# A change to a kernel

A Trainium2 kernel in raw Bass. Each change is traced through the code before it is run; then its result is given, and at the end why.

## The inputs

From the reference program:

~~~python
D_MODEL = 2048
BATCH = 1
SEQ = 512
DEPTH = 1
HEAD_DIM = 64
N_HEADS_A = 16
N_HEADS_B = 16
N_KV_B = 2
REP_B = N_HEADS_B // N_KV_B
D_A = N_HEADS_A * HEAD_DIM
D_B = N_HEADS_B * HEAD_DIM
D_KV_B = N_KV_B * HEAD_DIM
D_MIX = D_A + D_B
IN_COLS = 3 * D_A + D_B + 2 * D_KV_B
N_ALIBI = N_HEADS_A + N_HEADS_B
DILATED_CFG = ((128, 1), (512, 4), (2048, 16))
SWA_WINDOW = 128
BLK = 128
D_FF = -(-(8 * D_MODEL) // (3 * 256)) * 256
EPS = 1e-6
kernel_name = "hybrid_dilated_swa_sink_alibi"
_drawn_inputs = setup_inputs
def setup_inputs(seed: int = 0) -> dict:
    key = jax.random.key(seed)
    ks = jax.random.split(key, 12)
    f32 = jnp.float32
    x = jax.random.normal(ks[0], (BATCH, SEQ, D_MODEL), f32)
    attn_norm = 1.0 + 0.05 * jax.random.normal(ks[1], (DEPTH, D_MODEL), f32)
    w_in = jax.random.normal(ks[2], (DEPTH, D_MODEL, IN_COLS), f32) * D_MODEL ** -0.5
    sinks = 0.5 * jax.random.normal(ks[3], (DEPTH, N_HEADS_B), f32)
    out_norm_a = 1.0 + 0.05 * jax.random.normal(ks[4], (DEPTH, D_A), f32)
    out_norm_b = 1.0 + 0.05 * jax.random.normal(ks[5], (DEPTH, D_B), f32)
    w_out = jax.random.normal(ks[6], (DEPTH, D_MIX, D_MODEL), f32) * D_MIX ** -0.5
    ffn_norm = 1.0 + 0.05 * jax.random.normal(ks[7], (DEPTH, D_MODEL), f32)
    w_gate = jax.random.normal(ks[8], (DEPTH, D_MODEL, D_FF), f32) * D_MODEL ** -0.5
    w_up = jax.random.normal(ks[9], (DEPTH, D_MODEL, D_FF), f32) * D_MODEL ** -0.5
    w_down = jax.random.normal(ks[10], (DEPTH, D_FF, D_MODEL), f32) * D_FF ** -0.5
    final_norm = 1.0 + 0.05 * jax.random.normal(ks[11], (D_MODEL,), f32)
    return {"x": x, "attn_norm": attn_norm, "w_in": w_in, "sinks": sinks,
            "out_norm_a": out_norm_a, "out_norm_b": out_norm_b, "w_out": w_out,
            "ffn_norm": ffn_norm, "w_gate": w_gate, "w_up": w_up, "w_down": w_down,
            "final_norm": final_norm}
def setup_inputs(seed=0):
    import zlib
    import numpy as np
    out = dict(_drawn_inputs(seed))
    spreads = {}
    factors = {}
    for name, (base, spread) in spreads.items():
        noise = np.random.default_rng([zlib.crc32(name.encode()), seed]).standard_normal(out[name].shape)
        drawn = base * np.exp(spread * noise) if base else spread * noise
        out[name] = __import__('jax').numpy.asarray(drawn.astype(out[name].dtype))
    for name, factor in factors.items():
        out[name] = (out[name] * factor).astype(out[name].dtype)
    return out
~~~

## The kernel

This version passes the check below. Parts that the changes do not touch are left out, as marked.

~~~python
import numpy as np
import concourse.bass as bass
from concourse import mybir
from concourse.alu_op_type import AluOpType as ALU
ACT = mybir.ActivationFunctionType
AX_X = mybir.AxisListType.X
F32 = mybir.dt.float32
F32R = mybir.dt.float32r
BYTES = 4
P = 128
SEQ = 512
D = 2048
# ... lines 13 to 17 left out
FF = 5632
EPS = 1e-6
NT = SEQ // P
KD = D // P
NC = D // SEQ
# ... lines 23 to 31 left out
U_OUT = U_PAIR + 16 * PAIRS
U_DOWN = U_OUT + 64
TILES = FF // P
# ... lines 35 to 41 left out
DOUBLES = KD // 4
QUAD = 7
HALF = SEQ // 2
RING_T = 3
ALL_T = DOUBLES * TILES
FIRST = [(0, 0), (0, 1), (0, 2), (1, 0), (1, 1), (0, 3), (1, 2), (1, 3)]
LOOP_G = 6
BANK_Q, BANK_K, BANK_V = 0, 1, 4
BANK_S = (2, 3)
BANK_PT, BANK_O = 5, 7
BANK_G = (0, 4, 6, 1)
BANK_X = (2, 3, 5, 7)
BANK_SET = (BANK_G, BANK_X)
START_SPLITS = ([(0, 0), (0, 1)], [(0, 2)], [(0, 3), (1, 0)], [(1, 1)])
FIRST_SQ = 4 * (NC - 1)
LAST = [(t, n) for n in range(NC) for t in (0, 1)] + [(t, n) for t in (2, 3) for n in range(NC)]
# ... lines 58 to 63 stand in the diff
E_A = {b: (e, k0) for b, _, _, k0, _, e in S_A}
E_B = {b: (e, k0) for b, _, _, k0, _, e in S_B}
PT_A = [[(0, (0, 1, 2, 3), 0)], [(1, (1, 2, 3), 0), (3, (3,), 384)], [(2, (2, 3), 0)]]
PT_B = [[(0, (0, 1), 0), (1, (1, 2), 256)], [(2, (2, 3), 0), (3, (3,), 256)]]
ROUNDS = 10
HEAD = [("A", 0, 0), ("A", 1, 3), ("B", 0, 6), ("B", 1, 8)]
def build(nc, x, attn_norm, w_in, sinks, out_norm_a, out_norm_b, w_out, ffn_norm,
          w_gate, w_up, w_down, final_norm, c_dist, c_lnm, c_band, c_slope, c_ident, x_mid, gu_mid, out):
    spot = [(nc.sbuf_base + 63) // 64 * 64]
    def sb(name, shape, dt=F32, at=None):
        place = spot[0] if at is None else at
        size = int(np.prod(shape[1:])) * BYTES
        t = nc.alloc_sbuf_tensor_at(name, shape, dt, offset=place)
        if at is None:
            spot[0] = place + (size + 31) // 32 * 32
        assert place + size <= nc.sbuf_usable_end, name
        ends[name] = place + size
        return t
# ... lines 82 to 101 left out
    place_x = spot[0]
# ... lines 103 to 107 left out
    place_g = spot[0]
# ... lines 109 to 134 left out
    T_SIZE, RAW_SIZE, S_SIZE = 14336, 9216, 7168
    place_t1 = place_x + 8192
    place_raw1, place_raw0 = place_t1 + T_SIZE, place_t1 + T_SIZE + RAW_SIZE
    place_s = place_raw0 + RAW_SIZE
    place_act2 = place_att
    place_s4 = place_att + 16384
    place_t0 = place_s4 + 2 * T_SIZE
    place_ez = place_t0 + T_SIZE
    x_mix = [sb(f"x_mix{n}", [P, NT, SEQ], at=place_x + 8192 * ((n + 1) % NC)) for n in range(NC)]
    y_a = sb("y_a", [P, NT, D], at=place_y)
# ... lines 145 to 164 stand in the diff
    down_lo = sb("down_lo", [P, CHUNK, SEQ], F32R, at=place_s + 16384)
    x_res = sb("x_res", [P, NT, D], at=place_s + 32768)
    g_fin = sb("g_fin", [P, D], at=place_att)
    o_fin = sb("o_fin", [P, NC, SEQ], at=place_att + 8192)
    last_hi = sb("last_hi", [P, 12, SEQ], F32R, at=place_att + 16384)
    last_lo = sb("last_lo", [P, 12, SEQ], F32R, at=place_att + 40960)
    bank = [nc.alloc_psum_tensor(f"bank{i}", [P, 512], F32) for i in range(8)]
    def sem(name):
        return nc.alloc_semaphore(name)
    raw_loaded = [sem(f"raw_loaded{i}") for i in range(RING)]
    w_hi_done, w_lo_done, w_used = sem("w_hi_done"), sem("w_lo_done"), sem("w_used")
    x_loaded = [sem(f"x_loaded{i}") for i in range(2 * NC)]
    x_again = [sem(f"x_again{i}") for i in range(NC)]
    consts_loaded, ident_loaded, ones_done, gains_loaded = sem("consts_loaded"), sem("ident_loaded"), sem("ones_done"), sem("gains_loaded")
    xt_ready, xt_hi_done, xt_lo_done = sem("xt_ready"), sem("xt_hi_done"), sem("xt_lo_done")
    sq_done, sq_last_done, total_done, mean_done, inv_done = sem("sq_done"), sem("sq_last_done"), sem("total_done"), sem("mean_done"), sem("inv_done")
    wide_done, rbc_ready, rbc_done = sem("wide_done"), sem("rbc_ready"), sem("rbc_done")
    acc_taken, gains_turned, gains_done = sem("acc_taken"), sem("gains_turned"), sem("gains_done")
    qa_hi_done, qa_lo_done = sem("qa_hi_done"), sem("qa_lo_done")
    ka_hi_done, ka_lo_done = sem("ka_hi_done"), sem("ka_lo_done")
    qb_hi_done, qb_lo_done = sem("qb_hi_done"), sem("qb_lo_done")
    kb_hi_done, kb_lo_done = sem("kb_hi_done"), sem("kb_lo_done")
    vt_ready, va_hi_done, va_lo_done = sem("vt_ready"), sem("va_hi_done"), sem("va_lo_done")
    vbt_ready, vb_all_done = sem("vbt_ready"), sem("vb_all_done")
    vb_hi_done, vb_lo_done, zero_done = sem("vb_hi_done"), sem("vb_lo_done"), sem("zero_done")
    k_rest_zero = sem("k_rest_zero")
    s_ready, bias_done, low_done, sunk = sem("s_ready"), sem("bias_done"), sem("low_done"), sem("sunk")
    exp_done, sink_done, den_done, inv_den_done = sem("exp_done"), sem("sink_done"), sem("den_done"), sem("inv_den_done")
    p_ready, pt_ready, pt_hi_done, pt_lo_done = sem("p_ready"), sem("pt_ready"), sem("pt_hi_done"), sem("pt_lo_done")
    pv_done, o_low_done, o_sq_done, o_taken, sq_added = sem("pv_done"), sem("o_low_done"), sem("o_sq_done"), sem("o_taken"), sem("sq_added")
    ssq_ready, act_hi_done, act_lo_done = sem("ssq_ready"), sem("act_hi_done"), sem("act_lo_done")
    grp_ready, grp_taken, y_done = sem("grp_ready"), sem("grp_taken"), sem("y_done")
    gs_done, silu_done, act_done = sem("gs_done"), sem("silu_done"), sem("act_done")
    x_spilled = [sem(f"x_spilled{n}") for n in range(NC)]
    x_back = [sem(f"x_back{n}") for n in range(NC)]
# ... lines 200 to 207 stand in the diff
    scaled, stored = sem("scaled"), sem("stored")
    last_ready, gained, scaled_act = sem("last_ready"), sem("gained"), sem("scaled_act")
    w_in2, w_out2 = w_in[0], w_out[0]
    w_gate2, w_up2, w_down2 = w_gate[0], w_up[0], w_down[0]
    x2, out2 = x[0], out[0]
    gain_rows = probs[0]
    G_ATTN, G_FFN, G_OUT = 0, KD, 2 * KD
# ... lines 215 to 230 left out
    def with_bank(blocks, i):
        return max(j for j, b in enumerate(blocks) if b[1] == blocks[i][1]) + 1
    def wait_group(eng, group, t, last_unit):
        if t < NT - 1:
            eng.wait_ge(grp_ready, 3 * group + t + 1)
        else:
            eng.wait_ge(w_used, last_unit + 1)
    def place_of(i, j):
# ... lines 239 to 244 stand in the diff
        for dst, w in ((t_raw[r][:, 0:2, :, :], w_gate2), (t_raw[r][:, 7:9, :, :], w_up2)):
            yield (dst.rearrange("p j q c -> p (j q) c"),
                   w[512 * d:512 * (d + 1), bass.ds(g * P, P)].rearrange("(k p) c -> p k c", p=P))
    @block.sync
    def _(sp):
        def load(u4, s, src, first=False):
            if not first:
                sp.wait_ge(w_lo_done, 4 * u4 - 3 + s)
            dst = raw[:, s, :]
            if len(src.shape) == 3:
                dst = dst.rearrange("p (k c) -> p k c", c=P)
            sp.dma_start(dst, src).then_inc(raw_loaded[s], 16)
        def tall(w, j, col):
            return w[512 * j:512 * (j + 1), bass.ds(col, P)].rearrange("(k p) c -> p k c", p=P)
        sp.dma_start(ident[:, :], c_ident).then_inc(ident_loaded, 16)
        for n in range(2 * NC):
            cols = slice(256 * n, 256 * (n + 1))
            sp.dma_start(x_first[:, :, cols], x2[:, cols].rearrange("(t p) c -> p t c", p=P)).then_inc(x_loaded[n], 16)
# ... lines 263 to 270 left out
        with sp.Fori(0, 2) as g:
            for n in range(NC):
                for k in range(4):
                    load(U_OUT // 4 + 4 * g + n, k, w_out2[bass.ds(g * 512 + P * k, P), 512 * n:512 * (n + 1)])
        for n in range(NC):
            for k in range(8):
                load((U_OUT + 32 + 8 * n + k) // 4, k % 4, w_out2[D_A + P * k:D_A + P * (k + 1), 512 * n:512 * (n + 1)])
        def load_double(i, j):
            r = j % RING_T
            g, d = place_of(i, j)
            loads = list(double_loads(r, g, d))
# ... lines 282 to 291 stand in the diff
        for j in range(3, 8):
            load_double(0, j)
# ... lines 294 to 311 stand in the diff
            load_down(0, s)
        for k in (1, 2):
            sp.wait_ge(t_lo_done, ALL_T - 1)
            load_gu(0, k)
# ... lines 316 to 322 stand in the diff
                sp.wait_ge(t_used, ALL_T)
                load_gu(0, s + 1)
            if s in (8, 11, 18, 25):
                n = (8, 11, 18, 25).index(s)
# ... lines 327 to 338 stand in the diff
                if 8 <= s < 16:
                    load_gu(i + 1, s - 8)
        for s in range(32):
            load_down(CHUNKS - 1, s)
            if 8 <= s < 12:
                load_gu(CHUNKS, s - 8)
        for n in range(NC):
            for k in range(4):
                load(U_LAST // 4 + n, k, w_down2[FF - 512 + P * k:FF - 512 + P * (k + 1), 512 * n:512 * (n + 1)])
        for t in range(NT - 1):
            sp.wait_ge(scaled, t + 1)
            sp.dma_start(out2[P * t:P * (t + 1), :], x_res[:, t, :]).then_inc(stored, 16)
        sp.wait_ge(scaled, NT)
        sp.dma_start(out2[P * (NT - 1):SEQ, 0:D // 2], x_res[:, NT - 1, 0:D // 2]).then_inc(stored, 16)
        sp.wait_ge(stored, 16 * (NT + 1))
    @block.tensor
    def _(pe):
# ... lines 356 to 359 left out
        def turn_x(k):
# ... lines 361 to 363 left out
            for t in range(NT):
                mm = nc.tensor.transpose(b[:, P * t:P * (t + 1)], x_first[:, t, P * k:P * (k + 1)], ident[:, :])
            mm.then_inc(xt_ready, 1)
        def turn_mix(n):
            pe.wait_ge(grp_taken, 4 * (G_MIX + n) + 4)
            for q in range(NT):
                b = mix_bank(n, q)
                for t in range(NT):
                    mm = nc.tensor.transpose(b[:, P * t:P * (t + 1)], x_mix[n][:, t, P * q:P * (q + 1)], ident[:, :])
                mm.then_inc(xt_ready, 1)
        def spread_r(wide, count, b):
            pe.wait_ge(wide_done, count)
            for t in range(NT):
                mm = nc.tensor.matmul(bank[b][:, P * t:P * (t + 1)], wide[:, t, :], ident[:, :], start=True, stop=True)
            mm.then_inc(rbc_ready, 1)
        def tall_unit(u4, j, b, hh, hl):
            pe.wait_ge(w_lo_done, 4 * u4 + j + 1)
            for k in range(4):
                ws = slice(P * k, P * (k + 1))
                mm = three(bank[b][:, :], w_hi[:, j, ws], w_lo[:, j, ws], hh[:, 4 * j + k, :], hl[:, 4 * j + k, :],
# ... lines 384 to 390 left out
        def out_unit(g, s):
# ... lines 392 to 395 left out
            for t in range(NT):
# ... lines 397 to 400 left out
                mm = wide_products(t, bank[BANK_G[t]], act_hi[:, k, :], act_lo[:, k, :], k, k, k == 0, k == 3)
                if k == 3 and t < NT - 1:
                    mm.then_inc(grp_ready, 1)
            mm.then_inc(w_used, 1)
        def mix_unit(n, k):
# ... lines 406 to 409 left out
            for t in range(NT):
# ... lines 411 to 414 left out
                mm = wide_products(t, mix_bank(n, t), ah, al, k, k % 4, k == 0, k == 7)
                if k == 7 and t < NT - 1:
                    mm.then_inc(grp_ready, 1)
            mm.then_inc(w_used, 1)
        def double(j):
            r, (gj, d) = j % RING_T, place_of(0, j)
            pe.wait_ge(t_lo_done, j + 1)
            for q in range(2):
                sh, sl = s_hi[2 * d + q], s_lo[2 * d + q]
                for ti, si, which, h in PRODUCTS:
                    b = bank[BANK_SET[gj % 2][which]][:, HALF * h:HALF * (h + 1)]
# ... lines 426 to 431 stand in the diff
            pe.wait_ge(w_lo_done, U_DOWN + 32 * i + s + 1)
# ... lines 433 to 440 stand in the diff
                if k == 7 and t < NT - 1:
                    mm.then_inc(grp_ready, 1)
            mm.then_inc(w_used, 1)
        def scores(a, h, blocks):
            kind, odd, _ = HEAD[h]
            q, kh, kl = q_both[kind][odd], k_both[kind][odd], k_lo[kind][odd]
            for b, bk, c0, k0, keys, _ in blocks:
                qs, ks, s = slice(P * b, P * (b + 1)), slice(k0, k0 + keys), bank[bk][:, c0:c0 + keys]
                nc.tensor.matmul(s, q[:, qs], kh[:, ks], start=True, stop=False, skip_group_check=True)
                nc.tensor.matmul(s, q[:, qs], kl[:, ks], start=False, stop=True,
                                 skip_group_check=True).then_inc(s_ready, 1)
        def turn_p(a, h, r):
            kind, _, r0 = HEAD[h]
# ... lines 454 to 458 left out
            for kb, qbs, c0 in (PT_A if kind == "A" else PT_B)[r]:
                for n, qb in enumerate(qbs):
                    e, k0 = where[qb]
                    e += P * kb - k0
                    mm = nc.tensor.transpose(bank[BANK_PT][:, c0 + P * n:c0 + P * (n + 1)],
                                             probs[h % 2][:, e:e + P], ident[:, :])
            mm.then_inc(pt_ready, 1)
        def weigh_v(a, h, r):
# ... lines 467 to 472 left out
            for i, (kb, qbs, c0) in enumerate(rounds[r]):
# ... lines 474 to 477 left out
                mm = nc.tensor.matmul(o, v, pt_lo[:, buf, c0:c0 + n], start=False,
                                      stop=r == len(rounds) - 1 and i == len(rounds[r]) - 1, skip_group_check=True)
            mm.then_inc(pv_done, 1)
        def turn_v():
            for t in range(NT):
                mm = nc.tensor.transpose(bank[BANK_O][:, P * t:P * (t + 1)], proj[0][:, P * t:P * (t + 1)], ident[:, :])
            return mm
        def attend(s, a, kv):
            first = isinstance(a, int) and a == 0
# ... lines 487 to 599 left out
        for g in range(2):
            for s in range(16):
# ... lines 602 to 604 left out
                if g == 1 and s == 2:
                    pe.wait_ge(sq_added, 2 * PAIRS)
                    pe.wait_ge(pt_lo_done, ROUNDS * PAIRS)
                    for i, kind in enumerate("AB"):
                        for t in range(NT):
                            mm = nc.tensor.matmul(bank[BANK_PT][:, 4 * i + t:4 * i + t + 1],
                                                  sq_sum[kind][:, P * t:P * (t + 1)], ones[:, 0:1], start=True, stop=True)
                    mm.then_inc(ssq_ready, 1)
# ... lines 613 to 616 left out
                    turn_mix(n - 1)
        pe.wait_ge(s_raw_done, 30)
        for j in range(ALL_T):
            g, d = place_of(0, j)
            if g < 2:
# ... lines 622 to 637 stand in the diff
            for s in range(32):
                down_unit(i, s)
        for m, (t, n) in enumerate(LAST):
            if m % 2 and m < 8:
                continue
            todo = [(m, t), (m + 1, t + 1)] if m < 8 else [(m, t)]
            for k in range(4):
# ... lines 645 to 648 left out
                for mi, ti in todo:
# ... lines 650 to 655 left out
                    mm = three(b[:, :], down_hi[:, k, ts], down_lo[:, k, ts], wh, wl, k == 0, k == 3)
                    if k == 3:
                        mm.then_inc(last_ready, 1)
    @block.scalar
    def _(act):
        def split(u4, s, wait_slot=True):
            act.wait_ge(raw_loaded[s], 16 * (u4 + 1))
            if wait_slot:
                act.wait_ge(w_used, 4 * u4 + s - 3)
            nc.scalar.activation(w_hi[:, s, :], raw[:, s, :], ACT.Copy).then_inc(w_hi_done, 1)
# ... lines 666 to 701 left out
        def pt_high(a, h, r):
            kind, _, r0 = HEAD[h]
# ... lines 704 to 803 left out
        for dst, src in ((dist, c_dist), (lnm, c_lnm), (band, c_band), (slope, c_slope), (sink, sinks[0, :].partition_broadcast(P))):
# ... lines 805 to 819 left out
        def act_high(g, k):
# ... lines 821 to 823 left out
            dst = act_hi if g < 3 else act2_hi
            nc.scalar.activation(dst[:, k, :], o_t[:, 4 * g + k, :], ACT.Copy,
                                 scale=gains[:, G_OUT + 4 * g + k:G_OUT + 4 * g + k + 1]).then_inc(act_hi_done, 1)
        def s_high(j):
            act.wait_ge(s_sum_done, 3 * (j + 1))
            nc.scalar.activation(s_hi[j][:, :, :].rearrange("p a c -> p (a c)"),
                                 s_raws[j == 5][:, 2:9, :].rearrange("p a c -> p (a c)"), ACT.Copy).then_inc(s_hi_done, 1)
        def s_gained(j):
            n, q = j // 2, j % 2
            k = 4 * n + q
            act.wait_ge(xt_ready, KD + k + 3)
            if j == 5:
                act.wait_ge(x_spilled[0], 16)
                act.wait_ge(x_spilled[1], 16)
# ... lines 838 to 841 left out
            for slot, b, half, g in ((8, top, 0, g0), (7, top, 1, g0), (1, low, 0, g1), (0, low, 1, g1),
                                     (2, low, 1, neg_gain[:, k + 2:k + 3])):
                nc.scalar.activation(s_raws[j == 5][:, slot, :], b[:, HALF * half:HALF * (half + 1)], ACT.Copy, scale=g).then_inc(s_raw_done, 1)
        def spill_mix(n):
            act.wait_ge(grp_taken, 4 * (G_MIX + n) + 4)
            act.dma_start(x_mid[:, 512 * n:512 * (n + 1)].rearrange("(t p) c -> p t c", p=P), x_mix[n][:, :, :]).then_inc(x_spilled[n], 16)
        def t_high(i, j):
            r = j % RING_T
            act.wait_ge(t_sum_done, 2 * (24 * i + j) + 2)
            if not (isinstance(i, int) and i == 0 and j < RING_T):
# ... lines 852 to 864 stand in the diff
        for k in range(4):
            act_high(0, k)
        for g in range(2):
            for s in range(16):
                split(*ahead(U_OUT // 4 + 4 * g + s // 4, s % 4))
                if g == 0:
                    if s == 1:
                        for n in range(NC):
# ... lines 873 to 884 left out
        for n in range(NC):
            for k in range(8):
# ... lines 887 to 903 left out
                if n == 3 and k == 3:
# ... lines 905 to 909 left out
                    for r in range(2):
                        for dst, src in double_loads(r, 0, r):
                            act.dma_start(dst, src).then_inc(t_loaded[r], 16)
# ... lines 913 to 917 left out
        act.wait_ge(w_used, U_DOWN)
# ... lines 919 to 925 left out
        x_square(x_mix[NC - 1], NC - 1, junk[:, :], FIRST_SQ)
        for j in range(5, 8):
            t_high(0, j)
        def six_groups(i):
            for j in range(8, 32):
# ... lines 931 to 943 stand in the diff
        def silu(i, k):
            act.wait_ge(gs_done, 8 * i + k + 1)
            nc.scalar.activation(gu_s[k][:, 0, :], gu_s[k][:, 0, :], ACT.Silu).then_inc(silu_done, 1)
        def down_high(i, k):
            act.wait_ge(act_done, 8 * i + k + 1)
            if isinstance(i, int) and i == 0:
                act.wait_ge(t_used, ALL_T - 2)
            else:
                act.wait_ge(w_used, U_DOWN + 32 * (i - 1) + 24 + k + 1)
            nc.scalar.activation(down_hi[:, k, :], gu_s[k][:, 0, :], ACT.Copy).then_inc(act_hi_done, 1)
        def ahead_down(i, s):
            split(U_DOWN // 4 + 8 * i + (s + AHEAD) // 4, (s + AHEAD) % 4)
        def down(i, next_tiles):
            first = isinstance(i, int) and i == 0
            for s in range(32):
                ahead_down(i, s)
                if s == 0 and not first:
                    down_high(i, CHUNK - 1)
                if first and s + 2 < CHUNK:
# ... lines 963 to 970 stand in the diff
                    down_high(i + 1, s - 25)
                if first and s == 10:
# ... lines 973 to 986 stand in the diff
        down(CHUNKS - 1, 4)
        def squares_of(m0, count):
            for m in range(m0, m0 + count):
# ... lines 990 to 996 stand in the diff
        for j in range(4, 16):
            act.wait_ge(raw_loaded[j % 4], 16 * (U_LAST // 4 + j // 4 + 1))
            nc.scalar.activation(last_hi[:, j - 4, :], raw[:, j % 4, :], ACT.Copy).then_inc(w_hi_done, 1)
            if j in (9, 13):
# ... lines 1001 to 1004 left out
        act.wait_ge(gained, NC)
# ... lines 1006 to 1008 left out
        act.dma_start(out2[P * (NT - 1):SEQ, D // 2:D], x_res[:, NT - 1, D // 2:D]).then_inc(stored, 16)
    @block.vector
    def _(dve):
        def split(u4, s):
            dve.wait_ge(w_hi_done, 4 * u4 + s + 1)
            nc.vector.tensor_tensor(w_lo[:, s, :], raw[:, s, :], w_hi[:, s, :].bitcast(F32), ALU.subtract).then_inc(w_lo_done, 1)
# ... lines 1015 to 1039 left out
        def set_bias(a, h):
            kind, odd, _ = HEAD[h]
# ... lines 1042 to 1069 left out
        def pt_low(a, h, r):
            kind, _, r0 = HEAD[h]
# ... lines 1072 to 1209 left out
        def act_low(g, k):
            dst, hi = (act_lo, act_hi) if g < 3 else (act2_lo, act2_hi)
# ... lines 1212 to 1228 left out
        def add_a(n):
# ... lines 1230 to 1232 left out
            for t in range(NT):
                xt = x_mix[n][:, t, :]
                nc.vector.scalar_tensor_tensor(xt, y_a[:, t, 512 * n:512 * (n + 1)], inv[:, t:t + 1], xt,
                                               ALU.mult, ALU.add).then_inc(y_done, 1)
        def s_sums(j):
            dve.wait_ge(s_raw_done, 5 * (j + 1))
            nc.vector.tensor_tensor(s_raws[j == 5][:, 3:5, :], s_raws[j == 5][:, 1:9:7, :], s_raws[j == 5][:, 0:1, :].broadcast_to([P, 2, HALF]), ALU.add).then_inc(s_sum_done, 1)
            nc.vector.tensor_tensor(s_raws[j == 5][:, 5:7, :], s_raws[j == 5][:, 7:9, :], s_raws[j == 5][:, 0:2, :], ALU.subtract).then_inc(s_sum_done, 1)
            dve.wait_ge(s_sum_done, 3 * j + 2)
            nc.vector.scalar_tensor_tensor(s_raws[j == 5][:, 7, :], s_raws[j == 5][:, 8, :], -1.0, s_raws[j == 5][:, 7, :], ALU.mult, ALU.subtract).then_inc(s_sum_done, 1)
        def s_low(j):
            dve.wait_ge(s_hi_done, j + 1)
            nc.vector.tensor_tensor(s_lo[j][:, :, :], s_raws[j == 5][:, 2:9, :], s_hi[j][:, :, :].bitcast(F32), ALU.subtract).then_inc(s_lo_done, 1)
        def t_sums(i, j):
            r = j % RING_T
            x = t_raw[r][:, :, :, :].rearrange("p a q c -> p a (q c)")
            dve.wait_ge(t_loaded[r], 32 * (8 * i + j // RING_T + 1))
            nc.vector.tensor_tensor(x[:, 2:6, :].rearrange("p (a b) c -> p a b c", b=2),
                                    x[:, 0:9:8, :].unsqueeze(2).broadcast_to([P, 2, 2, HALF]),
                                    x[:, 1:8:6, :].unsqueeze(1).broadcast_to([P, 2, 2, HALF]), ALU.add).then_inc(t_sum_done, 1)
            nc.vector.tensor_tensor(x[:, 6, :], x[:, 7, :], x[:, 1, :], ALU.subtract).then_inc(t_sum_done, 1)
        def t_low(i, j):
            r = j % RING_T
            dve.wait_ge(t_hi_done, 24 * i + j + 1)
# ... lines 1257 to 1277 stand in the diff
            for s in range(16):
                split(*ahead(U_OUT // 4 + 4 * g + s // 4, s % 4))
                if g == 0:
                    if s == 0:
# ... lines 1282 to 1289 left out
                if g == 1 and s == 3:
                    dve.wait_ge(ssq_ready, 1)
                    nc.vector.tensor_scalar(mean[:, :], bank[BANK_PT][:, 0:8], 1.0 / D_A, EPS, ALU.mult, ALU.add).then_inc(mean_done, 1)
# ... lines 1293 to 1341 left out
                t_low(0, j - 1)
        def six_groups(i):
            for j in range(8, 32):
                t_sums(i, j)
# ... lines 1346 to 1356 stand in the diff
                    dve.wait_ge(inv_done, 3)
# ... lines 1358 to 1370 stand in the diff
        def gate_times_up(i, k):
            dve.wait_ge(silu_done, 8 * i + k + 1)
            nc.vector.tensor_tensor(gu_s[k][:, 0, :], gu_s[k][:, 0, :], gu_s[k][:, 1, :], ALU.mult).then_inc(act_done, 1)
        def down_low(i, k):
            low_half(down_lo[:, k, :], gu_s[k][:, 0, :], down_hi[:, k, :], act_hi_done, 16 + 8 * i + k + 1, act_lo_done)
        def ahead_down(i, s):
            split(U_DOWN // 4 + 8 * i + (s + AHEAD) // 4, (s + AHEAD) % 4)
        def add_down(i, n, t):
# ... lines 1379 to 1381 left out
            wait_group(dve, G_DOWN + 4 * i + n, t, U_DOWN + 32 * i + 8 * n + 7)
            nc.vector.scalar_tensor_tensor(x_res[:, t, cols], mix_bank(n, t)[:, :], r2_sign[:, t:t + 1], x_res[:, t, cols],
                                           ALU.mult, ALU.add).then_inc(grp_taken, 1)
        def down(i, next_tiles):
            first = isinstance(i, int) and i == 0
            for s in range(32):
                ahead_down(i, s)
                if s == 0 and not first:
                    down_low(i, CHUNK - 1)
                if first and s + 4 < CHUNK:
                    gate_scaled(0, s + 4)
                if first and s + 3 < CHUNK:
                    gate_times_up(0, s + 3)
# ... lines 1395 to 1402 stand in the diff
                            add_down(i, s // 8 - 1, t)
                        elif not first:
                            add_down(i - 1, NC - 1, t)
                if 12 <= s < 12 + next_tiles:
                    gate_scaled(i + 1, s - 12)
                if 14 <= s < 14 + next_tiles:
# ... lines 1409 to 1426 stand in the diff
        down(CHUNKS - 1, 4)
        split(U_LAST // 4, AHEAD)
        for t in range(NT):
            add_down(CHUNKS - 1, NC - 1, t)
        dve.wait_ge(gfin_loaded, 16)
        def add_last(m):
            t, n = LAST[m]
            cols = slice(512 * n, 512 * (n + 1))
            dve.wait_ge(last_ready, m + 1)
            nc.vector.scalar_tensor_tensor(x_res[:, t, cols], bank[LAST_BANK[m % 8]][:, :], r2_sign[:, t:t + 1], x_res[:, t, cols],
                                           ALU.mult, ALU.add).then_inc(grp_taken, 1)
            if t == NT - 1:
                dve.wait_ge(grp_taken, TAKEN_DOWN + m + 1)
                nc.vector.tensor_tensor(o_fin[:, n, :], x_res[:, t, cols], g_fin[:, cols], ALU.mult).then_inc(gained, 1)
        def finish_mean(t, squares_done):
            dve.wait_ge(sq_done, FIRST_SQ + 16 + squares_done)
            nc.vector.tensor_reduce(total[:, t:t + 1], sums[:, t, :], AX_X, ALU.add).then_inc(total_done, 1)
            dve.wait_ge(total_done, 3 + t)
            nc.vector.tensor_scalar(mean[:, t:t + 1], total[:, t:t + 1], 1.0 / D, EPS, ALU.mult, ALU.add).then_inc(mean_done, 1)
# ... lines 1446 to 1478 left out
    def _(pool):
        def invert(count, cols):
            pool.wait_ge(mean_done, count)
            nc.gpsimd.tensor_tensor(inv[:, cols], mean[:, cols], half[:, cols], ALU.pow).then_inc(inv_done, 1)
# ... lines 1483 to 1488 left out
        def add_squares(a, j):
            s = sq_sum["AB"[j]][:, :]
            pool.wait_ge(o_sq_done, 2 * a + j + 1)
            nc.gpsimd.tensor_tensor(s, s, squares[:, :], ALU.add).then_inc(sq_added, 1)
# ... lines 1493 to 1505 left out
        pool.wait_ge(zero_done, 2)
        invert(1, slice(0, NT))
        attend(0)
        with pool.Fori(1, PAIRS) as a:
# ... lines 1510 to 1516 stand in the diff
def constants():
    i = np.arange(P)[:, None]
    d = i + (SEQ - P) - np.arange(SEQ)[None, :]
    times = (d >= 0) * ((d <= 128) * 1 + (d % 4 == 0) + (d % 16 == 0))
# ... lines 1521 to 1531 left out
def kernel(**inputs):
# ... lines 1533 to 1538 left out
    for name, a in given.items():
        arrays[f"in_{name}"] = a
        args[name] = nc.dram_tensor(f"in_{name}", a.shape, mybir.dt.from_np(a.dtype), kind="ExternalInput").ap()
    args["x_mid"] = nc.dram_tensor("x_mid", (SEQ, D), F32, kind="Internal").ap()
    args["gu_mid"] = nc.dram_tensor("gu_mid", (TILES, P, 2 * SEQ), F32, kind="Internal").ap()
    args["out"] = nc.dram_tensor("out_x", (1, SEQ, D), F32, kind="ExternalOutput").ap()
# ... lines 1545 to 1547 left out
~~~

## The check

Each version is built for the chip and then run in the instruction-level simulator with its race detector on. The run must end, and the outputs must be finite and agree with the reference within bounds. A version can fail by a data race, a semaphore race, a deadlock, NaN or inf, wrong values, a read of memory that it has not written, or a refusal by the build. The simulator fills memory that was never written with NaN and refuses most reads of bytes that still belong to an earlier tile.

## Change 1, to the kernel above

~~~diff
--- before.py
+++ after.py
@@ -58,6 +58,10 @@
 LAST_BANK = (0, 4, 6, 1, 2, 3, 5, 7)
 PRODUCTS = [(1, 6, 0, 0), (4, 0, 0, 1), (0, 4, 1, 0), (6, 3, 1, 1), (2, 5, 2, 0), (3, 1, 2, 1), (5, 2, 3, 0)]
 BOTH, CROSS, OTHER, SPREAD = 0, 1, 2, 3
+SEVEN = [(0, 4, 4), (6, 3, 5), (5, 2, 6), (2, 5, 1), (3, 1, 2), (1, 6, 0), (4, 0, 3)]
+SEVEN_BANK = (0, 4, 6, 1, 2, 3, 5)
+POSTS = 5
+BANK_R2 = 7
 SPREAD_T = 27
 S_A = [(3, 2, 0, 0, 512, 768), (2, 3, 0, 0, 384, 384), (0, 3, 384, 0, 128, 0), (1, 2, 0, 0, 256, 128)]
 S_B = [(0, 2, 0, 0, 128, 0), (1, 2, 128, 0, 256, 128), (2, 3, 0, 128, 256, 384), (3, 3, 256, 256, 256, 640)]
@@ -145,20 +149,22 @@
     act2_hi = sb("act2_hi", [P, 4, SEQ], F32R, at=place_act2)
     act2_lo = sb("act2_lo", [P, 4, SEQ], F32R, at=place_act2 + 8192)
     places_s = [place_s + T_SIZE * j for j in range(4)] + [place_s4, place_s4 + T_SIZE, place_g, place_act2]
-    s_hi = [sb(f"s_hi{j}", [P, QUAD, HALF], F32R, at=places_s[j]) for j in range(KD // 2)]
-    s_lo = [sb(f"s_lo{j}", [P, QUAD, HALF], F32R, at=places_s[j] + S_SIZE) for j in range(KD // 2)]
+    s_two = [sb(f"s_two{j}", [P, 2, QUAD, HALF], F32R, at=places_s[j]) for j in range(KD // 2)]
+    s_hi = [s_two[j][:, 0, :, :] for j in range(KD // 2)]
+    s_lo = [s_two[j][:, 1, :, :] for j in range(KD // 2)]
     s_raws = [sb(f"s_raw{i}", [P, 9, HALF], at=at) for i, at in enumerate((place_ez, place_t1))]
     places_r = [place_raw0, place_raw1, place_w]
     places_t = [place_t0, place_t1, place_w + RAW_SIZE]
     t_raw = [sb(f"t_raw{r}", [P, 9, 2, P], at=places_r[r]) for r in range(RING_T)]
     t_hi = [sb(f"t_hi{r}", [P, QUAD, 2, P], F32R, at=places_t[r]) for r in range(RING_T)]
     t_lo = [sb(f"t_lo{r}", [P, QUAD, 2, P], F32R, at=places_t[r] + S_SIZE) for r in range(RING_T)]
-    gu_out = [sb(f"gu_out{r}", [P, 4, HALF], at=place_ez + 4096 * r) for r in range(2)]
-    crossed = sb("crossed", [P, 3, HALF], at=place_ez + 8192)
+    part = sb("part", [P, QUAD, HALF], at=place_ez)
+    part_low = sb("part_low", [P, QUAD, HALF], at=place_x)
     junk = sb("junk", [P, SEQ], at=place_ez + 9216)
-    r2_bc = sb("r2_bc", [P, SEQ], at=place_x)
-    r2_wide = sb("r2_wide", [P, NT, P], at=place_x + 6144)
-    places_u = [place_x + 2048, place_raw0, place_raw0 + 4096, place_raw1, place_raw1 + 4096,
+    junk_last = sb("junk_last", [P, SEQ], at=place_x)
+    r2_bc = sb("r2_bc", [P, SEQ], at=place_g + 14336)
+    r2_wide = sb("r2_wide", [P, NT, P], at=place_ez + 7168)
+    places_u = [place_ez + 7168, place_raw0, place_raw0 + 4096, place_raw1, place_raw1 + 4096,
                 place_t1, place_t1 + 4096, place_t1 + 8192]
     gu_s = [sb(f"gu_s{k}", [P, 2, SEQ], at=places_u[k]) for k in range(CHUNK)]
     down_hi = sb("down_hi", [P, CHUNK, SEQ], F32R, at=place_s)
@@ -200,8 +206,8 @@
     s_raw_done, s_sum_done, s_hi_done, s_lo_done = sem("s_raw_done"), sem("s_sum_done"), sem("s_hi_done"), sem("s_lo_done")
     t_loaded = [sem(f"t_loaded{r}") for r in range(RING_T)]
     t_sum_done, t_hi_done, t_lo_done, t_used = sem("t_sum_done"), sem("t_hi_done"), sem("t_lo_done"), sem("t_used")
-    crossed_done, post_done = sem("crossed_done"), sem("post_done")
-    gu_stored = [sem(f"gu_stored{r}") for r in range(2)]
+    prod_ready, bank_taken, folded, post_done = sem("prod_ready"), sem("bank_taken"), sem("folded"), sem("post_done")
+    gu_stored = sem("gu_stored")
     gu_loaded = [sem(f"gu_loaded{k}") for k in range(CHUNK)]
     neg_gain_done, sign_done = sem("neg_gain_done"), sem("sign_done")
     neg_done, gfin_loaded = sem("neg_done"), sem("gfin_loaded")
@@ -239,6 +245,9 @@
         return FIRST[j] if isinstance(i, int) and i == 0 and j < 8 else (LOOP_G * i + j // DOUBLES, j % DOUBLES)
     def used_by(i, gj):
         return (6, 8)[gj] if isinstance(i, int) and i == 0 and gj < 2 else 4 * (LOOP_G * i + gj) + 4
+    def taken_by(i, gj):
+        g = LOOP_G * i + gj
+        return 4 * (g + 1) if isinstance(g, int) and g < 2 else 14 * g - 6
     def half_banks(gj, which):
         return bank[BANK_SET[gj % 2][which]][:, :].rearrange("p (a c) -> p a c", c=HALF)
     def double_loads(r, g, d):
@@ -282,10 +291,6 @@
             sp.wait_ge(t_lo_done, 24 * i + j - 2)
             for dst, src in loads:
                 sp.dma_start(dst, src).then_inc(t_loaded[r], 16)
-        def store_gu(i, gj):
-            dst = gu_mid[bass.ds(LOOP_G * i + gj, 1), :, :].rearrange("o p c -> p (o c)")
-            sp.wait_ge(post_done, 4 * (LOOP_G * i + gj) + 4)
-            sp.dma_start(dst, gu_out[gj % 2][:, :, :].rearrange("p a c -> p (a c)")).then_inc(gu_stored[gj % 2], 16)
         sp.wait_ge(w_lo_done, U_DOWN)
         for dst, src in double_loads(2, 0, 2):
             sp.dma_start(dst, src).then_inc(t_loaded[2], 16)
@@ -294,18 +299,17 @@
         with sp.Fori(0, 7) as i:
             for j in range(8, 32):
                 load_double(i, j)
-                if j % 4 == 2:
-                    store_gu(i, j // 4 - 2)
         def load_gu(i, k):
             src = gu_mid[bass.ds(8 * i + k, 1), :, :].rearrange("o p c -> p (o c)")
             if isinstance(i, int) and i < 2:
-                sp.wait_ge(gu_stored[k % 2], 16 * (4 * i + k // 2 + 1))
+                sp.wait_ge(gu_stored, 16 * (8 * i + k + 1))
             if not (isinstance(i, int) and i == 0):
                 sp.wait_ge(act_lo_done, 16 + 8 * (i - 1) + k + 1)
             sp.dma_start(gu_s[k][:, :, :].rearrange("p a c -> p (a c)"), src).then_inc(gu_loaded[k], 16)
         def load_down(i, s):
             n, k = s // 8, s % 8
             load(U_DOWN // 4 + 8 * i + s // 4, s % 4, w_down2[bass.ds(i * 1024 + P * k, P), 512 * n:512 * (n + 1)])
+        sp.wait_ge(rbc_ready, 2)
         load_gu(0, 0)
         sp.wait_ge(t_lo_done, ALL_T - 2)
         for s in range(4):
@@ -316,7 +320,6 @@
         for k in (3, 4):
             sp.wait_ge(t_lo_done, ALL_T)
             load_gu(0, k)
-        store_gu(7, 0)
         for s in range(4, 32):
             load_down(0, s)
             if 4 <= s < 7:
@@ -327,12 +330,9 @@
                 sp.wait_ge(x_spilled[n], 16)
                 sp.dma_start(x_res[:, :, 512 * n:512 * (n + 1)],
                              x_mid[:, 512 * n:512 * (n + 1)].rearrange("(t p) c -> p t c", p=P)).then_inc(x_back[n], 16)
-            if s == 15:
-                store_gu(7, 1)
             if 16 <= s < 24:
                 load_gu(1, s - 16)
-        for r in range(2):
-            sp.wait_ge(gu_stored[r], 16 * TILES // 2)
+        sp.wait_ge(gu_stored, 16 * TILES)
         with sp.Fori(1, CHUNKS - 1) as i:
             for s in range(32):
                 load_down(i, s)
@@ -426,6 +426,24 @@
                     mm = three(b, t_hi[r][:, ti, q, :], t_lo[r][:, ti, q, :], sh[:, si, :], sl[:, si, :],
                                d == 0 and q == 0 and h == 0, d == DOUBLES - 1 and q == 1)
             mm.then_inc(t_used, 1)
+        def double_wide(j):
+            r, (g, d) = j % RING_T, (j // DOUBLES, j % DOUBLES)
+            pe.wait_ge(t_lo_done, j + 1)
+            for i, (ti, si, _) in enumerate(SEVEN):
+                b = bank[SEVEN_BANK[i]]
+                if d == 0 and g == 2:
+                    pe.wait_ge(bank_taken, 4 if i < 4 else i + 1)
+                elif d == 0:
+                    pe.wait_ge(bank_taken, taken_by(0, g - 2) + 2 * (i + 1))
+                for q in range(2):
+                    both = s_two[2 * d + q][:, :, si, :]
+                    nc.tensor.matmul(b[:, :].rearrange("p (a c) -> p a c", c=HALF), t_hi[r][:, ti, q, :], both,
+                                     start=d == 0 and q == 0, stop=False, skip_group_check=True)
+                    mm = nc.tensor.matmul(b[:, 0:HALF], t_lo[r][:, ti, q, :], both[:, 0, :], start=False,
+                                          stop=d == DOUBLES - 1 and q == 1, skip_group_check=True)
+                if d == DOUBLES - 1 and i < QUAD - 1:
+                    mm.then_inc(prod_ready, 1)
+            mm.then_inc(t_used, 1)
         def down_unit(i, s):
             n, k = s // 8, s % 8
             group = G_DOWN + 4 * i + n
@@ -433,8 +451,10 @@
             if n == 0:
                 pe.wait_ge(act_lo_done, 16 + 8 * i + k + 1)
             for t in range(NT):
-                if k == 0 and isinstance(i, int) and i == 0 and n < 2:
-                    pe.wait_ge(post_done, 4 * (TILES - 1 + n))
+                if k == 0 and isinstance(i, int) and i == 0 and n == 0:
+                    pe.wait_ge(bank_taken, taken_by(0, TILES - 2) + 2 * (t + 1))
+                elif k == 0 and isinstance(i, int) and i == 0 and n == 1:
+                    pe.wait_ge(bank_taken, taken_by(0, TILES - 1))
                 elif k == 0:
                     pe.wait_ge(grp_taken, 4 * group + t - 7)
                 mm = wide_products(t, mix_bank(n, t), down_hi[:, k, :], down_lo[:, k, :], k, k % 4, k == 0, k == 7)
@@ -622,16 +642,15 @@
                 pe.wait_ge(s_lo_done, 2 * d + 2)
             if g == 1 and d == 0:
                 pe.wait_ge(s_raw_done, 40)
-            if g >= 2 and d == 0:
-                pe.wait_ge(post_done, 4 * (g - 1))
-            if j == SPREAD_T + 1:
-                pe.wait_ge(rbc_done, 2)
-            double(j)
+            if g < 2:
+                double(j)
+            else:
+                double_wide(j)
             if j == 0:
                 turn_mix(NC - 1)
             if j == SPREAD_T:
-                pe.wait_ge(post_done, 4 * g)
-                spread_r(r2_wide, 2, BANK_SET[(g + 1) % 2][SPREAD])
+                pe.wait_ge(bank_taken, 8)
+                spread_r(r2_wide, 2, BANK_R2)
         for s in range(32):
             down_unit(0, s)
         with pe.Fori(1, CHUNKS) as i:
@@ -852,13 +871,41 @@
                 act.wait_ge(t_used, 24 * i + j - 2)
             nc.scalar.activation(t_hi[r][:, :, :, :].rearrange("p a q c -> p (a q c)"),
                                  t_raw[r][:, 1:8, :, :].rearrange("p a q c -> p (a q c)"), ACT.Copy).then_inc(t_hi_done, 1)
-        def cross(i, gj):
-            b = half_banks(gj, CROSS)
-            act.wait_ge(t_used, used_by(i, gj))
-            if not (isinstance(i, int) and i == 0 and gj == 0):
-                act.wait_ge(post_done, 4 * (LOOP_G * i + gj) - 2)
-            nc.scalar.activation(crossed[:, 0:2, :], b, ACT.Copy).then_inc(crossed_done, 1)
-            nc.scalar.activation(crossed[:, 2, :], b[:, 0, :], ACT.Copy).then_inc(crossed_done, 1)
+        def slots_free(i, gj, stored_too):
+            g = LOOP_G * i + gj
+            act.wait_ge(post_done, POSTS * g)
+            if stored_too:
+                act.wait_ge(gu_stored, 16 * g)
+        def take_halves(gj):
+            act.wait_ge(t_used, used_by(0, gj))
+            if gj == 0:
+                act.wait_ge(s_sum_done, 3 * 8)
+            else:
+                slots_free(0, gj, True)
+            for which, slots in ((BOTH, slice(0, 4, 3)), (CROSS, slice(4, 6)), (OTHER, slice(1, 3)), (SPREAD, slice(6, 7))):
+                b = half_banks(gj, which)
+                if which == SPREAD:
+                    b = b[:, 0:1, :]
+                nc.scalar.activation(part[:, slots, :], b, ACT.Copy).then_inc(bank_taken, 1)
+        def take_products(i, gj, i0=0, i1=QUAD):
+            g = LOOP_G * i + gj
+            for p in range(i0, i1):
+                b, slot = bank[SEVEN_BANK[p]], SEVEN[p][2]
+                if p == 0:
+                    slots_free(i, gj, False)
+                    if isinstance(g, int) and g == 2:
+                        act.wait_ge(x_spilled[NC - 1], 16)
+                        act.wait_ge(sq_done, FIRST_SQ + 16)
+                    else:
+                        act.wait_ge(folded, 16 * (g - 2))
+                if p == 3:
+                    slots_free(i, gj, True)
+                if p < QUAD - 1:
+                    act.wait_ge(prod_ready, (QUAD - 1) * (g - 2) + p + 1)
+                else:
+                    act.wait_ge(t_used, used_by(i, gj))
+                nc.scalar.activation(part_low[:, slot, :], b[:, HALF:2 * HALF], ACT.Copy).then_inc(bank_taken, 1)
+                nc.scalar.activation(part[:, slot, :], b[:, 0:HALF], ACT.Copy).then_inc(bank_taken, 1)
         act.wait_ge(kb_lo_done, 4)
         act.wait_ge(vb_lo_done, 4)
         act.wait_ge(neg_gain_done, 1)
@@ -931,13 +978,14 @@
                 first = isinstance(i, int) and i == 0
                 if first and j == SPREAD_T + 3:
                     act.wait_ge(rbc_ready, 2)
-                    nc.scalar.activation(r2_bc[:, :], half_banks(SPREAD_T // 4 + 1, SPREAD).rearrange("p a c -> p (a c)"),
-                                         ACT.Copy).then_inc(rbc_done, 1)
+                    nc.scalar.activation(r2_bc[:, :], bank[BANK_R2][:, :], ACT.Copy).then_inc(rbc_done, 1)
+                if j % 4 == 2 and not (first and j == 10):
+                    take_products(i, j // 4 - 1)
                 t_high(i, j)
                 if first and j == 8:
-                    cross(0, 0)
-                if j % 4 == 2:
-                    cross(i, j // 4 - 1)
+                    take_halves(0)
+                if first and j == 10:
+                    take_halves(1)
         six_groups(0)
         with act.Fori(1, 7) as i:
             six_groups(i)
@@ -963,8 +1011,6 @@
                     down_high(0, s + 2)
                 if first and s + 4 < CHUNK:
                     silu(0, s + 4)
-                if first and s == 6:
-                    cross(7, 1)
                 if 13 <= s < 13 + next_tiles:
                     silu(i + 1, s - 13)
                 if 25 <= s < 25 + next_tiles:
@@ -973,14 +1019,16 @@
                     act.dma_start(g_fin[:, :], final_norm.partition_broadcast(P)).then_inc(gfin_loaded, 16)
         act.wait_ge(t_used, ALL_T - 2)
         silu(0, 0)
-        silu(0, 1)
         split(U_DOWN // 4, 0)
         down_high(0, 0)
+        split(U_DOWN // 4, 1)
+        split(U_DOWN // 4, 2)
+        take_products(7, 1, 0, 5)
+        silu(0, 1)
+        take_products(7, 1, 5, QUAD)
+        down_high(0, 1)
         silu(0, 2)
-        split(U_DOWN // 4, 1)
-        down_high(0, 1)
         silu(0, 3)
-        split(U_DOWN // 4, 2)
         down(0, CHUNK)
         with act.Fori(1, CHUNKS - 1) as i:
             down(i, CHUNK)
@@ -990,7 +1038,7 @@
                 t, n = LAST[m]
                 act.wait_ge(grp_taken, TAKEN_DOWN + m + 1)
                 act.wait_ge(sq_done, FIRST_SQ + 16 + m)
-                nc.scalar.activation(junk[:, :], x_res[:, t, 512 * n:512 * (n + 1)], ACT.Square,
+                nc.scalar.activation(junk_last[:, :], x_res[:, t, 512 * n:512 * (n + 1)], ACT.Square,
                                      accum_out=sums[:, t, n:n + 1]).then_inc(sq_done, 1)
         split(U_LAST // 4, AHEAD)
         done = 0
@@ -1257,21 +1305,19 @@
             nc.vector.tensor_tensor(t_lo[r][:, :, :, :].rearrange("p a q c -> p (a q c)"),
                                     t_raw[r][:, 1:8, :, :].rearrange("p a q c -> p (a q c)"),
                                     t_hi[r][:, :, :, :].rearrange("p a q c -> p (a q c)").bitcast(F32), ALU.subtract).then_inc(t_lo_done, 1)
-        def post_first(i, gj):
-            g, z, b = LOOP_G * i + gj, gu_out[gj % 2], half_banks(gj, BOTH)
-            dve.wait_ge(t_used, used_by(i, gj))
-            dve.wait_ge(crossed_done, 2 * g + 2)
-            if not (isinstance(i, int) and i == 0 and gj < 2):
-                dve.wait_ge(gu_stored[gj % 2], 16 * (3 * i + gj // 2))
-            nc.vector.tensor_tensor(z[:, 0:4:3, :], b, crossed[:, 0:2, :], ALU.subtract).then_inc(post_done, 1)
-            nc.vector.tensor_tensor(z[:, 1:3, :], b, crossed[:, 1:3, :], ALU.add).then_inc(post_done, 1)
-        def post_second(i, gj):
-            g, z = LOOP_G * i + gj, gu_out[gj % 2]
-            dve.wait_ge(post_done, 4 * g + 2)
-            nc.vector.tensor_tensor(z[:, 1:3, :], half_banks(gj, OTHER), z[:, 1:3, :], ALU.add).then_inc(post_done, 1)
-            dve.wait_ge(post_done, 4 * g + 3)
-            nc.vector.tensor_tensor(z[:, 1:3, :], half_banks(gj, SPREAD)[:, 0:1, :].broadcast_to([P, 2, HALF]), z[:, 1:3, :],
-                                    ALU.add).then_inc(post_done, 1)
+        def post(i, gj):
+            g = LOOP_G * i + gj
+            if isinstance(g, int) and g < 2:
+                dve.wait_ge(bank_taken, taken_by(i, gj))
+            else:
+                dve.wait_ge(folded, 16 * (g - 1))
+            nc.vector.tensor_tensor(part[:, 1, :], part[:, 1, :], part[:, 5, :], ALU.add).then_inc(post_done, 1)
+            nc.vector.tensor_tensor(part[:, 2, :], part[:, 2, :], part[:, 4, :], ALU.add).then_inc(post_done, 1)
+            dve.wait_ge(post_done, POSTS * g + 2)
+            nc.vector.tensor_tensor(part[:, 1:3, :], part[:, 1:3, :], part[:, 0:4:3, :], ALU.add).then_inc(post_done, 1)
+            dve.wait_ge(post_done, POSTS * g + 3)
+            nc.vector.tensor_tensor(part[:, 1:3, :], part[:, 1:3, :], part[:, 6:7, :].broadcast_to([P, 2, HALF]), ALU.add).then_inc(post_done, 1)
+            nc.vector.tensor_tensor(part[:, 0:4:3, :], part[:, 0:4:3, :], part[:, 4:6, :], ALU.subtract).then_inc(post_done, 1)
         for k in range(4):
             act_low(0, k)
         for g in range(2):
@@ -1346,11 +1392,9 @@
                 t_low(i, j - 1)
                 first = isinstance(i, int) and i == 0
                 if first and j == 8:
-                    post_first(0, 0)
-                if j % 4 == 0:
-                    post_second(i, j // 4 - 2)
+                    post(0, 0)
                 if j % 4 == 3:
-                    post_first(i, j // 4 - 1)
+                    post(i, j // 4 - 1)
                 if first and j == 14:
                     row_means(2)
                 if first and j == 17:
@@ -1358,13 +1402,11 @@
                     nc.vector.tensor_copy(r2_sign[:, 0:2], inv[:, 0:2]).then_inc(sign_done, 1)
                     nc.vector.tensor_scalar(r2_sign[:, 2:4], inv[:, 2:4], -1.0, None, ALU.mult).then_inc(sign_done, 1)
                     dve.wait_ge(sign_done, 2)
-                    dve.wait_ge(x_spilled[NC - 1], 16)
                     widen_r(r2_wide, r2_sign)
         six_groups(0)
         with dve.Fori(1, 7) as i:
             six_groups(i)
         t_low(7, 7)
-        post_second(7, 0)
         def gate_scaled(i, k):
             dve.wait_ge(gu_loaded[k], 16 * (i + 1))
             nc.vector.tensor_tensor(gu_s[k][:, 0, :], gu_s[k][:, 0, :], r2_bc[:, :], ALU.mult).then_inc(gs_done, 1)
@@ -1395,8 +1437,7 @@
                 if first and s + 2 < CHUNK:
                     down_low(0, s + 2)
                 if first and s == 6:
-                    post_first(7, 1)
-                    post_second(7, 1)
+                    post(7, 1)
                 if s % 8 < 2:
                     for t in (2 * (s % 8), 2 * (s % 8) + 1):
                         if s >= 8:
@@ -1409,18 +1450,18 @@
                     gate_times_up(i + 1, s - 14)
                 if 25 <= s < 25 + next_tiles:
                     down_low(i + 1, s - 25)
-        for k in range(2):
-            gate_scaled(0, k)
+        gate_scaled(0, 0)
         gate_times_up(0, 0)
         split(U_DOWN // 4, 0)
         down_low(0, 0)
+        split(U_DOWN // 4, 1)
+        split(U_DOWN // 4, 2)
+        gate_scaled(0, 1)
+        gate_times_up(0, 1)
         gate_scaled(0, 2)
-        gate_times_up(0, 1)
-        split(U_DOWN // 4, 1)
+        gate_scaled(0, 3)
         down_low(0, 1)
-        gate_scaled(0, 3)
         gate_times_up(0, 2)
-        split(U_DOWN // 4, 2)
         down(0, CHUNK)
         with dve.Fori(1, CHUNKS - 1) as i:
             down(i, CHUNK)
@@ -1510,7 +1551,19 @@
             attend(a)
         add_squares(PAIRS - 1, 1)
         invert(2, slice(0, 2 * NT))
-        invert(3, slice(0, NT))
+        def store_gu(g):
+            pool.wait_ge(post_done, POSTS * (g + 1))
+            nc.gpsimd.dma_start(gu_mid[g, :, :], part[:, 0:4, :].rearrange("p a c -> p (a c)")).then_inc(gu_stored, 16)
+        def fold(g):
+            pool.wait_ge(bank_taken, taken_by(0, g))
+            nc.gpsimd.dma_start(part[:, :, :].rearrange("p a c -> p (a c)"), part_low[:, :, :].rearrange("p a c -> p (a c)"),
+                                accum_op=ALU.add).then_inc(folded, 16)
+        for g in range(TILES):
+            if g >= 2:
+                fold(g)
+            store_gu(g)
+            if g == 1:
+                invert(3, slice(0, NT))
         for t in range(NT):
             invert(4 + t, slice(t, t + 1))
     block.__exit__(None, None, None)
~~~

### Trace

1. The hunks in order.
 - Constants: `SEVEN`, `SEVEN_BANK`, `POSTS`, `BANK_R2`.
 - Buffers: `s_two` under `s_hi`/`s_lo`; `part` at `place_ez`, `part_low` and `junk_last` at `place_x`; `r2_bc`, `r2_wide` and `gu_s[0]` move.
 - Semaphores: `prod_ready`, `bank_taken`, `folded` and a single `gu_stored`; `taken_by` is new.
 - Sync queue: its stores go, `load_gu` waits on `gu_stored`, and a `rbc_ready` wait is added.
 - TensorE: `double_wide` for g >= 2, new waits in `down_unit`, `spread_r` into bank 7.
 - ScalarE: `take_halves` and `take_products` replace `cross`; the tail is reordered.
 - VectorE: `post` replaces `post_first`/`post_second`; tail reordered, one `x_spilled` wait dropped.
 - GpSimd: `store_gu`, `fold`, and a moved `invert(3, ...)`.

2. Do the seven products land in the right slots? Old banks gave z0=b0-c0, z3=b1-c1, z1=b0+c1+o0+s, z2=b1+c0+o1+s. `SEVEN` sends (1,6) to 0, (4,0) to 3, (0,4) to 4, (6,3) to 5, (2,5) to 1, (3,1) to 2, (5,2) to 6, matching `PRODUCTS`. `post` adds part 5 into 1 and part 4 into 2, then `part[:, 0:4:3, :]` (slots 0, 3), then slot 6, then subtracts 4:6 from 0 and 3. This agrees. The subtract overwrites slots 0 and 3 only after the third add completed (`post_done, POSTS * g + 3`). `take_halves` fills 0,3 / 4,5 / 1,2 / 6 likewise.

3. Is the accumulation legal? The first matmul writes all 512 columns with `start=d == 0 and q == 0`: t_hi*s_hi on the left, t_hi*s_lo on the right. The next adds t_lo*s_hi to the left half. `both` is [128, 2, 256] with 7168-byte steps in one partition. The Trainium skill's PSUM page says first_mm clears the whole bank's bits and last_mm has no effect, so the right half never receiving `stop` is harmless. One group owns each bank, so no bits are lost. Left plus right is the old three-term product, and the fold adds them.

4. Bank reuse. Group 0 used banks 0,4,6,1 and group 1 used 2,3,5,7. `take_halves(1)` increments to 5,6,7,8 for banks 2,3,5,7. For g=2, i<4 waits 4, and i=4,5,6 wait 5,6,7: correct. For g=3, `taken_by(0, 1)`=8 plus 2(i+1) is exactly both copies of product i of group 2. For g=43, `taken_by(0, 41)`=568 plus 2..14. The down start for n=0 waits 582+2(t+1), banks 0,4,6,1; n=1 waits 596, the total 8+14*42. Bank 7 is taken at 8 before `spread_r`, and ScalarE's read precedes 596. No bank is shared by two engines at once.

5. Slot reuse of `part`. `take_products` p=0..2 writes slots 4, 5, 6 after `post_done` 5g; p=3 on writes 1,2,0,3 and first waits `gu_stored` 16g. `part_low` waits `folded` 16(g-2), the folds of groups 2..g-1. `post` waits `folded` 16(g-1), including its own. Could a store and a fold overlap on the Pool queue? Fold g waits `taken_by(0, g)`, which ScalarE reaches only after `gu_stored` 16g. Hence one DMA per semaphore is outstanding at a time, and no partial count from two DMAs can satisfy a wait.

6. Is the fold DMA allowed? It is issued by `nc.gpsimd` with `accum_op=ALU.add`; the DMA page ties accumulation to SWDGE. Rows are 7*256 = 1792 fp32 elements, below the 2048 CCE maximum, and the destination names each element once. The page's loss case needs another access of the bytes in flight; step 5 excludes it.

7. First trips for a cycle. ScalarE j=8: `t_high`, then `take_halves(0)` with t_used 6. VectorE j=8: `post(0, 0)` at bank_taken 4. GpSimd stores. ScalarE j=10: `t_high(10)` needs t_used 8, from double 7; then `take_halves(1)` needs post_done 5 and gu_stored 16. TensorE double 8 then proceeds, so `t_high(11)` gets t_used 9. ScalarE j=14: `take_products(0, 2)` before `t_high(14)` needs t_used 12, hence t_lo_done 12, supplied at VectorE j=12 from `t_high(11)`. GpSimd's `invert(3)` needs mean_done 3 from VectorE j=14, before `post(2)` at j=15 waits for fold 2. No cycle.

8. A middle trip, i=3: j=10 takes g=19, j=30 takes g=24; VectorE j=11 and j=31 post the same. Trip 6 ends at g=42. `take_products(7, 1)` is g=43, and `post(7, 1)` at s=6 supplies the 44th. ScalarE's five products precede `silu(0, 1)`. They need post_done 215, already given by trip 6, and gu_stored 688. VectorE's splits and `gate_scaled(0, 1)` do not wait on products. `down_high(0, 1)` gets act_done 2 from `gate_times_up(0, 1)` after silu 2. `silu(0, 3)` has gs_done 4 before VectorE's `down_low(0, 1)`. The tail drains.

9. Bytes. `part` covers ez+0..7168, where `s_raws[0]` lived. t_used 6 includes d=3, whose `s_lo_done` 8 ends VectorE's last read. `r2_wide` is 7168..9216, `junk` 9216..11264, and `gu_s[0]` 7168..11264, loaded after `rbc_ready` 2, when TensorE has read `r2_wide` and the squares are long done. `part_low` is 7168 of the 8192 bytes before `place_t1`; x_mix[3] is released by x_spilled[3] and sq_done 28, and TensorE's `turn_mix` precedes prod_ready. `last_lo` ends at att+65536, below `gu_s[0]` at att+66560.

10. Does the dropped `rbc_done` wait expose `r2_bc`? ScalarE writes it before `t_high(30)`; `gate_scaled(0, 0)` follows `t_low(7, 7)`, which waits for the last `t_hi_done`. ScalarE is strict FIFO and the increment is on completion, so it closes. `r2_bc` sits just past `s_two[6]` at place_g+14336; what owns those bytes is in left-out lines, and no printed line puts live data there.

11. Forecast: counters, banks and slots close on every printed line. The riskiest new access is the fold's read-modify-write of `part` beside the stores. It is closed by `act.wait_ge(gu_stored, 16 * g)` ahead of `bank_taken` and by `dve.wait_ge(folded, 16 * (g - 1))`. The unseen owner of the `r2_bc` bytes is the remaining doubt. The version should pass.

Verdict before the run: it passes the check (chance of passing: 80 in 100).

### Result

The version passed the check. It also gave the right result on a Trainium2 chip.

## Why change 1 passed

A near version failed with a data race:

~~~text
RaceCondition: Single-core race (core 0)
WRITE(last_lo_152) without proper synchronization with prior op WRITE(junk_last_135) which is Activation instruction #1721, but this WRITE is only synchronized with Activation instructions through #1720.
Prior Instruction I-13779 : ACT Activation wait:S[sq_done]>=30 out=[dt.float32@junk_last_135_set:[[512, 128], [1, 512]], dt.float32@sums_57_set+1:[[16, 128], [1, 1]]] in=[dt.float32@x_res_148_set+512:[[8192, 128], [1, 512]], 0, 1, 0] func=ActivationFunctionType.Square  update:S[sq_done]++1
[cut]
~~~

From that version to this one:

~~~diff
--- before.py
+++ after.py
@@ -162,5 +162,5 @@
     part_low = sb("part_low", [P, QUAD, HALF], at=place_x)
     junk = sb("junk", [P, SEQ], at=place_ez + 9216)
-    junk_last = sb("junk_last", [P, SEQ], at=place_ez)
+    junk_last = sb("junk_last", [P, SEQ], at=place_x)
     r2_bc = sb("r2_bc", [P, SEQ], at=place_g + 14336)
     r2_wide = sb("r2_wide", [P, NT, P], at=place_ez + 7168)
~~~

What broke in the near version is scratch placement at the end, where `squares_of` now writes `junk_last`. In bytes, `place_ez` is `place_att` + 16384 + 3·14336 = `place_att` + 59392. `last_lo` starts at `place_att` + 40960 and spans 24576 bytes, so it ends at 65536.

With `junk_last` at `place_ez`, its 2048 bytes are exactly slot 9 of `last_lo`. That is the message's pair: a `last_lo` write synchronized with Activation only through #1720, while the Square writing `junk_last` is #1721. The Square's `S[sq_done]>=30` is 12 + 16 + 2, so m = 2. The engine writing `last_lo` is cut from the message; likely VectorE.

`at=place_x` keeps it right. `place_x`..+2048 lies before `place_t1` = `place_x` + 8192. The lines that set `place_att` against `place_x` are left out, but the passing run reports no race with `last_lo` there. The other printed tenants are finished: `x_mix[3]` was released earlier, and the last fold out of `part_low` is awaited by `dve.wait_ge(folded, 16 * (g - 1))` in `post`, on whose store the later loads depend.

The deciding rule, from the message: writes by instructions of different engines to the same bytes need a synchronizing wait. In this version `junk_last` and `last_lo` share no bytes, so that pair needs none.

The fold beside the stores is closed by `act.wait_ge(gu_stored, 16 * g)` and that `folded` wait.

The trace in hindsight. Steps 4, 5, 7 and 8 carried the pass; their counts recompute: 582, 596, 215, 688, groups 19, 24, 42. Step 11's "counters, banks and slots close on every printed line" held in the run, but it did not cover byte placement: `junk_last`, named in step 1, was never tested, and its placement is what the near version got wrong. Step 9 computed `last_lo` ending at `place_att` + 65536 but compared it only with `gu_s[0]`. Step 10 left the owner of the `r2_bc` bytes open because the lines are left out; the passing run settles that nothing harmful sits there in this version. The right chip result also fits step 6's view that the accumulating DMA is legal.

To carry over. When a change moves a scratch buffer onto reused bytes, compute its byte range against every buffer live at its last use, including late ones placed from another base, and find the wait for each overlap.
